# A change to a kernel

A Trainium2 kernel in Tile. Each change is traced through the code before it is run; then its result is given, and at the end why.

## The inputs

From the reference program:

~~~python
D_MODEL = 1024
BATCH = 1
SEQ = 1024
DEPTH = 1
HEAD_DIM = 64
DIL_GROUPS = ((128, 1), (512, 4), (2048, 16))
N_DIL_GROUPS = 3
A_HEADS_PER_GROUP = 4
A_HEADS = N_DIL_GROUPS * A_HEADS_PER_GROUP
A_WIDTH = A_HEADS * HEAD_DIM
A_OUT = A_HEADS_PER_GROUP * HEAD_DIM
SB_HEADS = 8
SB_WIDTH = SB_HEADS * HEAD_DIM
BLOCK = 128
ROPE_THETA = 10000.0
MEM_LEN = 256
X_HEADS = 4
X_HEAD_DIM = 128
X_WIDTH = X_HEADS * X_HEAD_DIM
D_FF = ((8 * D_MODEL // 3 + 127) // 128) * 128
CONV_WIDTH = 3
EPS = 1e-6
IN_COLS = 3 * A_WIDTH + 3 * SB_WIDTH + 2 * D_MODEL
CHUNK = 64
N_META = 16
Q_BLOCK = 128
NEG_INF = -1e30
ROPE_BASE = 10000.0
FOX_HEADS = 8
FOX_HEAD_DIM = D_MODEL // (2 * FOX_HEADS)
FOX_WIDTH = FOX_HEADS * FOX_HEAD_DIM
MLA_HEADS = 8
MLA_NOPE_DIM = 64
MLA_ROPE_DIM = 32
MLA_V_DIM = D_MODEL // (2 * MLA_HEADS)
MLA_Q_RANK = D_MODEL // 4
MLA_KV_RANK = D_MODEL // 8
MLA_QK_DIM = MLA_NOPE_DIM + MLA_ROPE_DIM
MLA_WIDTH = MLA_HEADS * MLA_V_DIM
D_IN = sum(IN_SPLITS)
def setup_inputs(seed=0):
    out = dict(first_inputs(seed))
    for name, value in second_inputs(seed + 1).items():
        if name != "x":
            out[name + "_2"] = value
    return out
def setup_inputs(seed=0):
    import zlib
    import numpy as np
    out = dict(_drawn_inputs(seed))
    spreads = {}
    factors = {'ln_mix_g': 3.94,
     'b_gate': 8.0,
     'ln_x_g': 8.0,
     'ln_mem_g': 8.0,
     'q_norm_2': 6.078,
     'kv_norm_2': 3.896,
     'ln_ffn_g': 5.76,
     'conv_b': 6.079}
    for name, (base, spread) in spreads.items():
        noise = np.random.default_rng([zlib.crc32(name.encode()), seed]).standard_normal(out[name].shape)
        drawn = base * np.exp(spread * noise) if base else spread * noise
        out[name] = __import__('jax').numpy.asarray(drawn.astype(out[name].dtype))
    for name, factor in factors.items():
        out[name] = (out[name] * factor).astype(out[name].dtype)
    return out
~~~

## The kernel

This version passes the check below. Parts that the changes do not touch are left out, as marked.

~~~python
import numpy as np
import concourse.bass as bass
import concourse.tile as tile
from concourse import mybir
from concourse.masks import make_identity
F32 = mybir.dt.float32
F32R = mybir.dt.float32r
BF16 = mybir.dt.bfloat16
AF = mybir.ActivationFunctionType
ALU = mybir.AluOpType
AX = mybir.AxisListType
PSUM = bass.MemoryType.PSUM
ADD, SUB, MUL, MAX = ALU.add, ALU.subtract, ALU.mult, ALU.max
P = 128
T = 1024
NM = 16
L = T + NM
D = 1024
KT = D // P
# ... lines 20 to 22 left out
XBLK = [(b * P, P) for b in range(8)]
LBLK = [(0, NM)] + [(NM + b * P, P) for b in range(8)]
XCH = [(0, 512), (512, 1024)]
LCH = [(0, 272), (272, 656), (656, 1040)]
# ... lines 27 to 44 left out
    def __call__(self, name, bufs=1, side="left", space=None):
# ... lines 46 to 52 left out
    def close(self, *ps):
        for p in ps:
            for i in range(len(self.open) - 1, -1, -1):
                if self.open[i][0] is p:
                    self.open.pop(i)[1].__exit__(None, None, None)
                    break
            else:
                raise KeyError
# ... lines 61 to 63 left out
def build(tc, aps):
    nc = tc.nc
    V, A, G, E = nc.vector, nc.scalar, nc.gpsimd, nc.tensor
    pools = Pools(tc)
    uid = [0]
    def nm(s):
        uid[0] += 1
        return f"{s}_{uid[0]}"
# ... lines 72 to 79 left out
    def dma(out, in_):
        return nc.sync.dma_start(out, in_)
    phase("const")
    C = pools("const")
    small = C.tile([P, NSMALL], F32, name="small")
    dma(small, aps["small"])
    ident = C.tile([P, P], F32, name="ident")
# ... lines 87 to 89 left out
    ones = C.tile([P, P], F32, name="ones")
    V.memset(ones, 1.0)
    def sm(name, i=0, rows=slice(0, P)):
        c, w = SMALL[name]
        return small[rows, c + i:c + i + 1]
# ... lines 95 to 104 left out
    W = pools("weights")
    def stile(w=8):
        return SM.tile([P, w], F32, name=nm("s"), tag=f"s{w}")
# ... lines 108 to 117 left out
        E.matmul(ps, hi, rh, start=start, stop=False)
        E.matmul(ps, hi, rl, start=False, stop=False)
        E.matmul(ps, lo, rh, start=False, stop=stop)
    def proj_steps(src, rhs, chunks, evac, tag="pj", late=None):
        kt = len(rhs)
        w = []
        def step(x, a, b):
            def go():
                if x == 0:
                    w.extend(wload(src, kt * P))
                hi, lo = w
                ps = ptile(tag)
                for k in range(kt):
                    c = slice(k * P, (k + 1) * P)
                    rh, rl = rhs[k]
                    mm3(ps[:, :b - a], hi[:, c], lo[:, c], rh[:, a:b], rl[:, a:b], k == 0, k == kt - 1)
                if late is None:
                    evac(ps[:, :b - a], a, b)
                else:
                    late.append((evac, ps[:, :b - a], a, b))
            return (kt * (b - a) / 4096.0, go)
        return [step(x, a, b) for x, (a, b) in enumerate(chunks)]
    def run(steps):
        for _, go in steps:
            go()
    def proj(*args, **kw):
        run(proj_steps(*args, **kw))
    def weave(main, fill):
        tm, tf = sum(w for w, _ in main) or 1.0, sum(w for w, _ in fill) or 1.0
        dm = df = 0.0
        fill = list(fill)
        for w, go in main:
            go()
            dm += w
            while fill and (df + fill[0][0] / 2) / tf <= dm / tm:
                df += fill[0][0]
                fill.pop(0)[1]()
        run(fill)
    cur = {}
    def psum(name, **bufs):
        if cur:
            pools.close(cur["pool"])
        cur.update(pool=pools(name, space=PSUM), bufs=bufs)
    def ptile(tag):
        return cur["pool"].tile([P, 512], F32, name=nm(tag), tag=tag, bufs=cur["bufs"][tag])
    phase("norms")
    def colsum(ss, blks, out, inv, tag="t"):
        ps = ptile(tag)
        for b, (c0, rows) in enumerate(blks):
            E.matmul(ps[:rows, 2 * b:2 * b + 2], ss[:, c0:c0 + rows], ones[:, 0:2], start=True, stop=True)
        nb = len(blks)
        v = ps[:, :2 * nb].rearrange("p (b t) -> p b t", t=2)[:, :, 0]
        if blks[0][1] < P:
            r0 = blks[0][1]
            V.memset(out[:, 0:1], 1.0)
            V.tensor_scalar(out[:r0, 0:1], v[:r0, 0:1], inv, None, MUL)
            V.tensor_scalar(out[:, 1:nb], v[:, 1:nb], inv, None, MUL)
        else:
            V.tensor_scalar(out[:, :nb], v, inv, None, MUL)
    def rsqrt(out, v, nb):
        t = stile(16)
        s = stile(16)
        V.tensor_scalar(v, v, EPS, None, ADD)
        A.activation(s[:, :nb], v, AF.Sqrt)
        V.reciprocal(out, s[:, :nb])
        V.tensor_tensor(t[:, :nb], out, out, MUL)
        V.tensor_tensor(t[:, :nb], t[:, :nb], v, MUL)
        V.tensor_scalar(t[:, :nb], t[:, :nb], -0.5, 1.5, MUL, ADD)
        V.tensor_tensor(out, out, t[:, :nb], MUL)
    def rowbc(row, r, blks, dpool, tag="t"):
        per = []
        grp = []
        n = 0
        for b, (_, w) in enumerate(blks):
            if n + w > 512:
                per.append(grp)
                grp, n = [], 0
            grp.append((b, n, w))
            n += w
        per.append(grp)
        o = 0
        for grp in per:
            ps = ptile(tag)
            for (b, n, w) in grp:
                dg = dpool.tile([P, P], F32, name=nm("dg"), tag="dg", bufs=3)
                V.tensor_scalar(dg[:w, :w], ident[:w, :w], r[:w, b:b + 1], None, MUL)
                E.matmul(ps[:, n:n + w], ones[:w, :], dg[:w, :w], start=True, stop=True)
            tot = grp[-1][1] + grp[-1][2]
            A.copy(row[:, o:o + tot], ps[:, :tot])
            o += tot
    def sq_acc(ss, src, first, dpool, tag="sq", n=T, eng=V):
        if first:
            A.activation(ss, src, AF.Square)
        else:
            sq = dpool.tile([P, n], F32, name=nm("sq"), tag=tag, bufs=2)
            A.activation(sq, src, AF.Square)
            eng.tensor_tensor(ss, ss, sq, ADD)
    def hl_scale(hi, lo, src, scale):
        A.activation(hi, src, AF.Copy, scale=scale)
        V.scalar_tensor_tensor(lo, src, scale, f(hi), MUL, SUB)
    def hl(hi, lo, src, eng=V):
        A.copy(hi, src)
        eng.tensor_tensor(lo, src, f(hi), SUB)
    turn = {"n": 0, "by": "AV"}
# ... lines 222 to 232 left out
    def split_q(qA, qB, src, va, vb, scale=None):
# ... lines 234 to 250 left out
    def to_tokens(vt, src, blks):
        j = 0
        while j < len(blks):
# ... lines 254 to 256 left out
            for i in range(n):
                c0, w = blks[j + i]
# ... lines 259 to 261 left out
    def ev_v(vt, blks, ps, a, b, scale, pool):
# ... lines 263 to 267 left out
        js = [j for j, (c0, w) in enumerate(blks) if a <= c0 < b]
        to_tokens(vt[:, js[0]:js[-1] + 1, :], t, [(blks[j][0] - a, blks[j][1]) for j in js])
    def tpv(items, o, pool):
# ... lines 271 to 274 left out
        for g0 in range(0, len(items), 4):
# ... lines 276 to 282 left out
            for x, (pa, rows, va, h) in enumerate(grp):
                E.matmul(o[64 * h:64 * h + 64, :], va, at[:rows, x * P:(x + 1) * P],
                         start=h not in seen, stop=last[h] == g0 + x)
                seen[h] = 1
    class Bufs:
        def __init__(self, pool, **bufs):
            self.bufs = {}
            self.add(pool, **bufs)
        def add(self, pool, **bufs):
            self.pool = pool
            self.bufs.update((t, (pool, n)) for t, n in bufs.items())
        def tile(self, shape, dt, name, tag):
            pool, n = self.bufs.get(tag, (self.pool, 1))
# ... lines 296 to 302 stand in the diff
    psum("psA", pj=2, s=3, t=2, o=1)
    U = pools("u1")
    rbc = U.tile([P, T], F32, name="rbc")
    u = []
    rcol = C.tile([P, 8], F32, name="rcol")
    SET0 = pools("set0", side="right")
    ATF_ = pools("atf", side="right")
    ATF = Bufs(ATF_, at=3, f=3)
    RAW_ = pools("raw", side="right")
    RAW = Bufs(RAW_, raw=6)
# ... lines 313 to 321 left out
    acc = [ptile("pj"), ptile("pj"), ptile("s"), ptile("s")]
    for k in range(KT):
        xt = N1.tile([P, T], F32, name=nm("x"), tag="x", bufs=6)
# ... lines 325 to 340 left out
    def raw_proj(wi):
        raw, par = raw_tiles()
        st = proj_steps(w1[wi], u, XCH, lambda ps, a, b: A.copy(raw[:, a:b], ps))
# ... lines 344 to 366 left out
    SET1 = pools("set1", side="right")
    PW_ = pools("pw", side="right")
    PW = Bufs(PW_, P=4)
# ... lines 370 to 380 left out
    def dil_proj(mt, tl, pre=None):
        g = mt // 2
        dil = (1, 4, 16)[g]
        pv_, pc_ = perm(g)
        steps = []
        q = pre[0] if pre else raw_proj(mt)
        k = pre[1] if pre else raw_proj(6 + mt)
        if not pre:
            steps += q[2]
        def q2():
            tl.extend(set_tiles(mt))
            rope_a(q[0], q[1])
            split_q(tl[0], tl[1], q[0], pv_, pc_)
        steps.append((0.01, q2))
        if not pre:
            steps += k[2]
        def k2():
            rope_a(k[0], k[1])
            split_k(tl[2], tl[3], tl[4], k[0], pv_, pc_)
            dup_k(tl[2], tl[3])
        steps.append((0.01, k2))
        vf = []
        def evv(ps, a, b):
            if not vf:
                vf.append(RAW.tile([P, T], F32, nm("raw"), "raw"))
            out = vf[0][:, a:b] if g == 0 else pc_(vf[0])[:, :, a // dil:b // dil]
            V.tensor_tensor(out, pv_(ps), pv_(rbc[:, a:b]), MUL)
        steps += proj_steps(w1[12 + mt], u, XCH, evv)
        steps.append((0.05, lambda: to_tokens(tl[5], vf[0], XBLK)))
        return steps
    def dil_attn(mt, tl):
        g = mt // 2
        st = {}
        def block(i):
            qA, qB, kA, kB, kl, vt = tl
# ... lines 416 to 423 left out
            pr = PW.tile([P, 2, 256], F32, nm("P"), "P")
            mx, ng = stile(2), stile(2)
# ... lines 426 to 436 left out
            for h in range(2):
                A.activation(pr[:, h, :n], pr[:, h, :n], AF.Exp, scale=0.125, bias=ng[:, h:h + 1],
                             accum_out=stats[:, 1, hs + h, i:i + 1])
# ... lines 440 to 442 left out
            if i % 4 == 3:
                t = ATF.tile([P, 512], F32, nm("f"), "f")
                A.copy(t, o)
                dma(scratch["uA"][mt * P:(mt + 1) * P, (i - 3) * P:(i + 1) * P], t)
        return [(1.0, lambda i=i: block(i)) for i in range(8)]
    def stick_proj(p, tl):
        steps = []
        def evq(ps, a, b):
            if not tl:
                tl.extend(set_tiles(p))
            split_q(tl[0], tl[1], ps, same, cols(a, b))
        steps += proj_steps(w1[18 + p], u, XCH, evq)
        def evk(ps, a, b):
            t = ATF.tile([P, 512], F32, nm("f"), "f")
            V.tensor_tensor(t, ps, rbc[:, a:b], MUL)
            split_k(tl[2], tl[3], tl[4], t, same, cols(a, b))
        steps += proj_steps(w1[22 + p], u, XCH, evk)
        steps.append((0.01, lambda: dup_k(tl[2], tl[3])))
        steps += proj_steps(w1[26 + p], u, XCH, lambda ps, a, b: ev_v(tl[5], XBLK, ps, a, b, rbc, ATF))
        return steps
    tl = []
    run(dil_proj(0, tl, first))
    for mt in range(6):
        nx = []
        if mt < 5:
            weave(dil_attn(mt, tl), dil_proj(mt + 1, nx))
        else:
            weave(dil_attn(mt, tl), stick_proj(0, nx))
        tl = nx
    for s_ in range(2):
        ps = ptile("t")
        E.transpose(ps[:96, :P], stats[:, s_].rearrange("p h b -> p (h b)"), ident)
        t = ATF.tile([96, P], F32, nm("stt"), "f")
        A.copy(t, ps[:96, :P])
        dma(scratch["st"][s_ * 96:(s_ + 1) * 96, :], t)
    pools.close(PW_, SET1, RAW_)
    phase("comb")
    TYH = pools("yh")
    PS_ = pools("pst", side="right")
    PST = Bufs(PS_, P=4)
    phase("stick")
    SET1 = pools("set1b", side="right")
    sets[1] = SET1
    TM = pools("comb", side="right")
    stv = scratch["st"].rearrange("(s g j b) t -> s g j (b t)", s=2, g=3, j=4)
    st2 = scratch["st2"].rearrange("(s g j) t -> s g j t", s=2, g=3)
    ml = [[None] * 3, [None] * 3]
    for g in (1, 2, 0):
        for s_ in range(2):
            t = TM.tile([32, P], F32, name=nm("ml"))
            if g == 0:
                dma(t, scratch["st"][s_ * 96:s_ * 96 + 32, :])
# ... lines 495 to 521 left out
    for p in range(2):
        acc = TY.tile([P, T], F32, name=nm("yacc"), tag="yacc", bufs=1)
        for g in range(3):
            ua = TY.tile([P, T], F32, name=nm("ua"), tag="ua", bufs=1)
            wb = TY.tile([P, T], F32, name=nm("wb"), tag="wb", bufs=1)
            mt = 2 * g + p
# ... lines 528 to 539 left out
    TG_ = pools("gates", side="right")
    TG = Bufs(TG_, gt=3)
    def stick_attn(p, tl):
        st = {}
        def block(i):
            qA, qB, kA, kB, kl, vt = tl
# ... lines 546 to 550 left out
            for h in range(2):
                q, kk, r = ((qA, kA), (qB, kB))[h] + (HEADS[h],)
                pr = PST.tile([P, T + 16], F32, nm("P"), "P")
                G.memset(pr[:, n:n + 1], 1.0)
                qs = slice(i * P, (i + 1) * P)
                for (a, b) in pieces(n):
                    ps = ptile("s")
                    E.matmul(ps[:, :b - a], q[:, qs], kk[:, a:b], start=True, stop=False)
                    E.matmul(ps[:, :b - a], q[r, qs], kl[r, a:b], start=False, stop=b < n)
                    if b == n:
                        E.matmul(ps[:, b - a - P:b - a], identb, m_strict, start=False, stop=True)
                    A.activation(pr[:, a:b], ps[:, :b - a], AF.Sigmoid, scale=nrc[:, i:i + 1])
                rev = pr[:, 0:n][:, ::-1]
                V.tensor_tensor_scan(rev, rev, rev, 1.0, MUL, ALU.bypass)
                V.tensor_tensor(pr[:, 0:n], pr[:, 1:n + 1], pr[:, 0:n], SUB)
                pt.append(pr)
            tpv([(pt[h][:, j * P:(j + 1) * P], P, vt[:, j, 64 * h:64 * h + 64], h)
                 for j in range(i + 1) for h in range(2)], o[:, (i % 4) * P:(i % 4 + 1) * P], ATF)
            if i % 4 == 3 and p == 3:
                if i == 3:
                    oh.append((TBO.tile([P, T], F32R, name=nm("ohh")), TBO.tile([P, T], F32R, name=nm("ohl"))))
                c = slice((i - 3) * P, (i + 1) * P)
                hl(oh[3][0][:, c], oh[3][1][:, c], o)
            elif i % 4 == 3:
                t = ATF.tile([P, 512], F32, nm("f"), "f")
                A.copy(t, o)
                dma(scratch["oB"][p * P:(p + 1) * P, (i - 3) * P:(i + 1) * P], t)
        return [(1.0 + i, lambda i=i: block(i)) for i in range(8)]
    def gate_steps(m):
        g = {}
        def ev(key, col):
            def go(ps, a, b):
                if key not in g:
                    g[key] = TG.tile([P, T], F32, nm("gt"), "gt")
                t = g[key][:, a:b]
                V.tensor_tensor(t, ps, rbc[:, a:b], MUL)
                A.activation(t, t, AF.Tanh, scale=0.5, bias=hb[:, col:col + 1])
            return go
        def evy(ps, a, b):
            t = g["a"][:, a:b]
            V.scalar_tensor_tensor(t, t, 1.0, ps, ADD, MUL)
        steps = proj_steps(w1[38 + m], u, XCH, ev("b", 8 + m))
        steps.append((0.01, lambda: dma(scratch["tb"][m * P:(m + 1) * P, :], g["b"])))
        steps += proj_steps(w1[30 + m], u, XCH, ev("a", m))
        steps += proj_steps(aps["w_branch_a"][m], yh, XCH, evy)
        steps.append((0.01, lambda: dma(scratch["mixA"][m * P:(m + 1) * P, :], g["a"])))
        return steps
    for p in range(3):
        nx = []
        fill = stick_proj(p + 1, nx)
        for m in ((), (0, 1, 2, 3), (4, 5, 6, 7))[p]:
            fill += gate_steps(m)
        weave(stick_attn(p, tl), fill)
        tl = nx
    pools.close(TG_, TYH, U)
    phase("mem")
    NMEM = 256
    TXM = pools("mem")
    kx = TXM.tile([P, 2, 4, NMEM], F32R, name="kx")
    vx = TXM.tile([P, 2, 512], F32, name="vx")
    kvx = scratch["kvx"].rearrange("(a p) n -> a p n", p=P)
    mem = {}
    def mem_norm():
        mt_ = TXM.tile([P, KT, NMEM], F32, name="mem")
        dma(mt_, aps["memT"].rearrange("(k p) t -> p k t", p=P))
        umh = TXM.tile([P, KT, NMEM], F32R, name="umh")
        uml = TXM.tile([P, KT, NMEM], F32R, name="uml")
        ssm = TXM.tile([P, NMEM], F32, name="ssm")
        for k in range(KT):
            hl_scale(umh[:, k], uml[:, k], mt_[:, k], sm("ln_mem_g", k))
            sq_acc(ssm, mt_[:, k], k == 0, TXM, n=NMEM)
        v = stile(16)
        rm = stile(16)
        rmb = TXM.tile([P, NMEM], F32, name="rmb")
        colsum(ssm, XBLK[:2], v[:, :2], 1.0 / D)
        rsqrt(rm[:, :2], v[:, :2], 2)
        rowbc(rmb, rm, XBLK[:2], TXM)
        mem["r"] = rmb
        mem["u"].extend((umh[:, k], uml[:, k]) for k in range(KT))
    mem["u"] = [None] * 0
    class Lazy:
        def __len__(self):
            return KT
        def __getitem__(self, k):
            return mem["u"][k]
    def mem_k(j):
        def ev(ps, a, b):
            t = TXM.tile([P, NMEM], F32, name=nm("kf"), tag="kf", bufs=2)
            V.tensor_tensor(t, ps, mem["r"], MUL)
            hl(kx[:, 0, j], kx[:, 1, j], t)
        return proj_steps(aps["w_xkv"][j], Lazy(), [(0, NMEM)], ev)
    def mem_v(j):
        def ev(ps, a, b):
            t = TXM.tile([P, NMEM], F32, name=nm("kf"), tag="kf", bufs=2)
            V.tensor_tensor(t, ps, mem["r"], MUL)
            p2 = ptile("t")
            for c in range(2):
                E.transpose(p2[:, c * P:(c + 1) * P], t[:, c * P:(c + 1) * P], ident)
            A.copy(vx[:, :, j * P:(j + 1) * P], p2[:, :256].rearrange("p (c d) -> p c d", c=2))
        return proj_steps(aps["w_xkv"][4 + j], Lazy(), [(0, NMEM)], ev)
    TBO = pools("oh")
    oh = []
    def oh_step(k):
        def go():
            t = TBO.tile([P, T], F32, name=nm("of"), tag="of", bufs=1)
            dma(t, scratch["oB"][k * P:(k + 1) * P, :])
            a_, b_ = TBO.tile([P, T], F32R, name=nm("ohh")), TBO.tile([P, T], F32R, name=nm("ohl"))
            hl(a_, b_, t)
            oh.append((a_, b_))
        return [(0.01, go)]
    for j in range(3):
        run(oh_step(j))
    TB = pools("brb")
    fill = [(0.01, mem_norm)]
    for j in range(4):
        fill += mem_k(j) + mem_v(j)
    def mem_out():
        for x in range(2):
            dma(kvx[x], f(kx)[:, x].rearrange("p j n -> p (j n)"))
        dma(kvx[2], vx.rearrange("p c d -> p (c d)"))
    fill.append((0.01, mem_out))
    weave(stick_attn(3, tl), fill)
    pools.close(SET1, PS_, ATF_, SET0)
    phase("mix")
    MIX = pools("mix", side="right")
    mix = []
    for m in range(8):
        ma = TB.tile([P, T], F32, name=nm("ma"), tag="ma", bufs=2)
        tb = TB.tile([P, T], F32, name=nm("tb"), tag="tb", bufs=2)
        dma(ma, scratch["mixA"][m * P:(m + 1) * P, :])
        dma(tb, scratch["tb"][m * P:(m + 1) * P, :])
        a_, b_ = MIX.tile([P, T], F32R, name=nm("mh")), MIX.tile([P, T], F32R, name=nm("ml"))
        def evy(ps, a, b):
            V.scalar_tensor_tensor(tb[:, a:b], tb[:, a:b], 1.0, ps, ADD, MUL)
            V.tensor_tensor(tb[:, a:b], tb[:, a:b], ma[:, a:b], ADD)
            hl_scale(a_[:, a:b], b_[:, a:b], tb[:, a:b], 0.5)
        proj(aps["w_branch_b"][m], oh, XCH, evy)
        mix.append((a_, b_))
    pools.close(TB, TBO, TXM)
    phase("wout")
    psum("psB", pj=6, t=2)
    H = pools("h")
    h = [H.tile([P, L], F32, name=nm("h"), tag="h", bufs=8)[:, :T] for _ in range(KT)]
    def new_u(name, w=T):
        U = pools(name)
        return U, [(U.tile([P, w], F32R, name=nm("uh")), U.tile([P, w], F32R, name=nm("ul")))
                   for _ in range(KT)]
    UX, ux = new_u("ux")
    TN = pools("tn")
    ss = TN.tile([P, T], F32, name=nm("ss"))
    for m in range(8):
        dma(h[m], aps["xT"][m * P:(m + 1) * P, :])
        proj(aps["w_out"][m], mix, XCH,
             lambda ps, a, b: V.tensor_tensor(h[m][:, a:b], ps, h[m][:, a:b], ADD))
        hl_scale(*ux[m], h[m], sm("ln_x_g", m))
        sq_acc(ss, h[m], m == 0, TN)
    phase("cross")
    psum("psC", pj=2, s=3, t=2, o=1)
# ... lines 709 to 727 left out
                q.extend((TX.tile([P, T], F32R, nm("qh"), "qh"), TX.tile([P, T], F32R, nm("ql"), "ql")))
            hl(q[0][:, a:b], q[1][:, a:b], ps)
        return proj_steps(aps["w_xq"][hd], ux, XCH, ev)
    def cross_attn(hd, q):
        def half(c):
            qh, ql = q
            pr4 = []
            for i2 in range(2):
                ps = ptile("s")
                pr = TP.tile([P, 2, NMEM], F32, nm("P"), "P")
# ... lines 738 to 746 left out
                for i1 in range(2):
                    A.activation(pr[:, i1], ps[:, i1 * NMEM:(i1 + 1) * NMEM], AF.Exp,
                                 scale=xsc[:, i + i1:i + i1 + 1], bias=mx[:, i1:i1 + 1],
                                 accum_out=ls[:, i1:i1 + 1])
# ... lines 751 to 770 left out
    TP = Bufs(TP_, P=5, at=3)
# ... lines 772 to 779 left out
    TN = pools("tn2")
# ... lines 781 to 790 left out
    TFA = Bufs(TFA_, ah=6, al=6)
    TF_ = pools("mlp", side="right")
    TF = Bufs(TF_, ut=2)
    cw = SMALL["conv_w"][0]
    parts = [(0, 4), (4, 8), (8, 12), (12, 17), (17, 22)]
    def up(mt, late=None):
# ... lines 797 to 821 left out
    for ev, ps, a, b in late:
        ev(ps, a, b)
    for (f0, f1) in parts:
        act = []
        for j in range(f0, f1):
# ... lines 827 to 830 left out
            a_ = TFA.tile([P, T], F32R, nm("ah"), "ah")
            b_ = TFA.tile([P, T], F32R, nm("al"), "al")
            hl(a_, b_, cg)
            act.append((a_, b_))
        if f1 == NFF:
            pools.close(TC_, TF_, RB, UF)
            U2, u2 = new_u("u2", L)
            TN = pools("tn3")
# ... lines 839 to 845 left out
        for m in range(8):
            proj(aps["w_down"][m, :, f0 * P:f1 * P], act, XCH,
                 lambda ps, a, b: V.tensor_tensor(h[m][:, a:b], ps, h[m][:, a:b], ADD))
            if f1 == NFF:
                uh_, ul_ = u2[m]
                hg = TN.tile([P, T], F32, name=nm("hg"), tag="hg", bufs=2)
# ... lines 852 to 858 left out
    B2 = pools("b2", side="right")
    rhob = B2.tile([P, L], F32, name="rhob")
    krh = B2.tile([P, L], F32R, name="krh")
    XC2 = [(NM + a, NM + b) for a, b in XCH]
    TGF_ = pools("foxf", side="right")
    TG = Bufs(TGF_, f=4)
    def fox_proj(p, tl, late=None):
        steps = []
        def evq(ps, a, b):
            if not tl:
                tl.extend(H.tile([P, T], F32R, name=nm("q"), tag="h", bufs=8) for _ in range(2))
            t = TG.tile([P, 512], F32, nm("f"), "f")
            V.tensor_tensor(t, ps, rhob[:, a:b], MUL)
            split_q(tl[0], tl[1], t, same, cols(a - NM, b - NM), scale=0.125)
# ... lines 873 to 881 left out
        def evv(ps, a, b):
            if a == 0:
                tl.append(TG.tile([P, 9, P], F32, nm("vt"), "vt"))
            ev_v(tl[5], LBLK, ps, a, b, rhob, TG)
        steps += proj_steps(w2[8 + p], u2, LCH, evv)
        def evg(ps, a, b):
            if a == NM:
                for hh in range(2):
                    t = H.tile([P, L], F32, name=nm("bias"), tag="h", bufs=8)
                    dma(t, scratch["cum"][2 * p + hh:2 * p + hh + 1, :].broadcast_to([P, L]))
                    tl.append(t)
                tl.append(TG.tile([P, T], F32, nm("gt"), "gt"))
            ev_gate(tl[8][:, a - NM:b - NM], ps, a, b, TG)
        steps += proj_steps(w2[12 + p], u2, XC2, evg)
        return steps
    def ev_gate(g_, ps, a, b, pool):
        t = pool.tile([P, 512], F32, nm("f"), "f")
# ... lines 899 to 908 stand in the diff
    run(proj_steps(w2[19], u2, LCH, lambda ps, a, b: V.tensor_tensor(kf[:, a:b], ps, rhob[:, a:b], MUL),
                   late=late))
    tl = []
    fp = fox_proj(0, tl, late)
    run(fp[:2])
    r4 = C.tile([P, 9], F32, name="r4")
    rx = C.tile([P, 9], F32, name="rx")
    rho = C.tile([P, 9], F32, name="rho")
    v = stile(16)
    v2 = stile(16)
    XB = LBLK[1:]
    V.memset(r4[:, 0:1], 1.0)
    colsum(ss, XB, v[:, :8], 1.0 / D)
    colsum(ss2, LBLK, v2[:, :9], 1.0 / D)
    rsqrt(r4[:, 1:9], v[:, :8], 8)
    V.tensor_tensor(v2[:, :9], v2[:, :9], r4, MUL)
    V.tensor_tensor(v2[:, :9], v2[:, :9], r4, MUL)
    rsqrt(rx, v2[:, :9], 9)
    V.tensor_tensor(rho, rx, r4, MUL)
# ... lines 928 to 934 stand in the diff
    t32 = TK.tile([32, L], F32, name="t32")
    V.tensor_tensor(kr, kf[0:32], tr[0:32], MUL)
    V.tensor_tensor(t32, kf[32:64], tr[32:64], MUL)
    V.tensor_tensor(kr, kr, t32, ADD)
    A.copy(krh[0:32], kr)
    V.tensor_tensor(krh[32:64], kr, f(krh)[0:32], SUB)
    lr = slice(64, 72)
    lg = TK.tile([P, L], F32, name="lg")
    e1 = TK.tile([P, L], F32, name="e1")
    V.tensor_scalar(lg[lr], kf[lr], sm("b_f_2", 0, lr), None, ADD)
    V.scalar_tensor_tensor(e1[lr], lg[lr], -1.0, lg[lr], MUL, MAX)
    A.activation(e1[lr], e1[lr], AF.Exp, scale=-1.0)
    A.activation(e1[lr], e1[lr], AF.Ln, bias=1.0)
    V.tensor_scalar(lg[lr], lg[lr], 0.0, None, ALU.min)
    V.tensor_tensor(lg[lr], e1[lr], lg[lr], SUB)
    V.tensor_tensor_scan(e1[lr], lg[lr], lg[lr], 0.0, ADD, ALU.bypass)
    dma(scratch["cum"], e1[lr])
    pools.close(TK, TN)
    TG_ = pools("fox", side="right")
    TG.add(TG_, kA=2, kB=2, kl=1, vt=2, P=5, at=3, gt=1)
    phase("fox")
    def fox_attn(p, tl):
        st = {}
        def block(i):
            qA, qB, kA, kB, kl, vt = tl[:6]
            bias, gt = tl[6:8], tl[8]
# ... lines 961 to 966 left out
            for hh in range(2):
                q, kk, r = ((qA, kA), (qB, kB))[hh] + (HEADS[hh],)
                pr = TG.tile([P, L], F32, nm("P"), "P")
                mx, ng = stile(4), stile(2)
                qs = slice(i * P, (i + 1) * P)
                for x, (a, b) in enumerate(pcs):
# ... lines 973 to 975 left out
                    if b == n:
                        E.matmul(ps[:, b - a - P:b - a], identb, m_causal, start=False, stop=True)
                    V.tensor_tensor_reduce(out=pr[:, a:b], in0=ps[:, :b - a], in1=bias[hh][:, a:b], op0=ADD,
                                           op1=MAX, scale=1.0, scalar=-3e38, accum_out=mx[:, x:x + 1])
                V.tensor_reduce(ng[:, 0:1], mx[:, :len(pcs)], AX.X, MAX, negate=True)
                A.activation(pr[:, :n], pr[:, :n], AF.Exp, bias=ng[:, 0:1], accum_out=ng[:, 1:2])
                V.reciprocal(ng[:, 1:2], ng[:, 1:2])
                V.tensor_scalar(pr[:, :n], pr[:, :n], ng[:, 1:2], None, MUL)
                pt.append(pr)
            tpv(pv_items(pt, vt, i), o[:, (i % 4) * P:(i % 4 + 1) * P], TG)
            if i % 4 == 3:
                t = TG.tile([P, 512], F32, nm("f"), "f")
                c = slice((i - 3) * P, (i + 1) * P)
                V.scalar_tensor_tensor(t, o, 0.5, gt[:, c], MUL, MUL)
                dma(scratch["oF"][p * P:(p + 1) * P, c], t)
        return [(1.3 + i, lambda i=i: block(i)) for i in range(8)]
    def pv_items(pt, vt, i):
# ... lines 993 to 1004 stand in the diff
            dma(scratch["mg"][(x - 3) * P:(x - 2) * P, a - NM:b - NM], g_)
        return proj_steps(w2[17 + x], u2, XC2, evm)
    turn["by"] = "AAV"
    run(fp[2:])
    for p in range(3):
        nx = []
        fill = fox_proj(p + 1, nx)
        for x in ((0, 1), (2, 3), (4, 5, 6))[p]:
            fill += side_proj(x)
        weave(fox_attn(p, tl), fill)
        tl = nx
    pools.close(U2)
    phase("mla")
    TQ = pools("lat")
    def tq(s, dt=F32R, w=T):
        return TQ.tile([P, w], dt, name=nm(s), tag="tq", bufs=8)
    cs = [tq("csq", F32) for _ in range(2)]
    cq = [(tq("cqh"), tq("cql")) for _ in range(2)]
    ckh, ckl = tq("ckh", w=L), tq("ckl", w=L)
# ... lines 1024 to 1071 stand in the diff
                kl = H.tile([P, L], F32R, name=nm("kl"), tag="h", bufs=8)
                r0 = 64 if hh == 0 else 0
                for x in range(2):
                    dma(f(kh)[r0 + 32 * x:r0 + 32 * x + 32], f(krh)[0:32])
                    dma(f(kl)[r0 + 32 * x:r0 + 32 * x + 32], f(krh)[32:64])
                tl.append((kh, kl))
# ... lines 1078 to 1086 stand in the diff
            ev_v(tl[4], LBLK, ps, a, b, None, fp_)
        steps += proj_steps(aps["w_ukv"][4 + p], ck, LCH, evv)
        return steps
    nx = []
# ... lines 1091 to 1098 stand in the diff
            vt = tl[4]
# ... lines 1100 to 1108 stand in the diff
            o = st["o"]
            n = NM + P * (i + 1)
# ... lines 1111 to 1119 stand in the diff
                    ps = ptile("s")
                    w = b - a
                    mm3(ps[:, :w], qh[:, qs], ql[:, qs], kh[:, a:b], kl[:, a:b], True, True)
                    z0 = 640 - w if b == n else 0
# ... lines 1124 to 1143 stand in the diff
        def tile(self, shape, dt, name, tag):
# ... lines 1145 to 1198 stand in the diff
    for k in range(8):
        raw = W.tile([P, D], F32, name=nm("wr"), tag="wr", bufs=2)
        dma(raw, aps["w_out_2"][k * P:(k + 1) * P, :])
        if k < 2:
            a_ = W.tile([P, D], F32R, name=nm("wh"), tag="wh", bufs=2)
            b_ = W.tile([P, D], F32R, name=nm("wl"), tag="wl", bufs=2)
        else:
            a_, b_ = TW.tile([P, D], F32R, name=nm("woh")), TW.tile([P, D], F32R, name=nm("wol"))
        hl(a_, b_, raw)
        ws.append((a_, b_))
    gpb = TO.tile([P, D], F32, name="gpb")
    dma(gpb, aps["norm_post_2"].broadcast_to([P, D]))
    for b in range(8):
        xt = TO.tile([P, D], F32, name=nm("xt"), tag="xt", bufs=2)
        dma(xt, scratch["x2t"][b * P:(b + 1) * P, :])
        y = TO.tile([P, D], F32, name=nm("y"), tag="y", bufs=2)
        sq = TO.tile([P, 512], F32, name=nm("sq"), tag="sq", bufs=2)
        st = stile(4)
        pss = []
        for n in range(2):
            ps = ptile("pj")
# ... lines 1220 to 1242 left out
def layouts(inp):
# ... lines 1244 to 1254 left out
    fq, fk, fv, fl, fg, cq, ckv, kr, mg = np.split(w, cut[:-1], axis=1)
# ... lines 1256 to 1258 left out
    tl = []
# ... lines 1260 to 1263 left out
    out["w_uq"] = _tiles(np.concatenate(tl, axis=1))
# ... lines 1265 to 1288 left out
    rk = np.concatenate([c, c, -sn, sn], axis=0).astype(np.float32)
# ... lines 1290 to 1308 left out
    aps = {n: nc.dram_tensor(n, a.shape, F32, kind="ExternalInput").ap() for n, a in arrays.items()}
# ... lines 1310 to 1314 left out
~~~

## The check

Each version is built for the chip and then run in the instruction-level simulator with its race detector on. The run must end, and the outputs must be finite and agree with the reference within bounds. A version can fail by a data race, a semaphore race, a deadlock, NaN or inf, wrong values, a read of memory that it has not written, or a refusal by the build. The simulator fills memory that was never written with NaN and refuses most reads of bytes that still belong to an earlier tile. Tile gives a tile its slot at its first write; tiles of one tag take their slots in the order in which the code first writes them, while other ready work may be reordered; a deadlock over slots is found when the kernel is built.

## Change 1, to the kernel above

~~~diff
--- before.py
+++ after.py
@@ -296,7 +296,7 @@
             return pool.tile(shape, dt, name=name, tag=tag, bufs=n)
     scratch = {n: tc.dram_tile([s, w], F32, name=n) for n, s, w in (
         ("oB", 512, T), ("mixA", D, T), ("tb", D, T), ("uA", 768, T), ("st", 96 * 2, P), ("st2", 24, T),
-        ("wA", 12, T), ("hg", D, T), ("x2t", T, D), ("oF", 512, T), ("cum", 8, L), ("kvx", 3 * P, 1024),
+        ("wA", 12, T), ("hg", D, T), ("x2t", T, D), ("oF", 512, T), ("oM", 384, T), ("cum", 8, L), ("kvx", 3 * P, 1024),
         ("mg", 512, T), ("cq", 256, T), ("ckv", P, L))}
     w1, w2 = aps["w_in"], aps["w_in_2"]
     phase("norm1")
@@ -899,10 +899,23 @@
         V.tensor_tensor(t, ps, rhob[:, a:b], MUL)
         A.activation(g_, t, AF.Tanh, scale=0.5)
         V.scalar_tensor_tensor(g_, g_, 1.0, t, ADD, MUL)
-    def ev_rho(dst, ps, a, b, pool):
+    def ev_rho(dst, sums, ps, a, b, pool):
+        n = b - a
         t = pool.tile([P, 512], F32, nm("f"), "f")
-        V.tensor_tensor(t[:, :b - a], ps, rhob[:, a:b], MUL)
-        dma(dst, t[:, :b - a])
+        V.tensor_tensor(t[:, :n], ps, rhob[:, a:b], MUL)
+        dma(dst, t[:, :n])
+        sq = pool.tile([P, 512], F32, nm("fs"), "f")
+        A.activation(sq[:, :n], t[:, :n], AF.Square)
+        js = [j for j, (c0, w) in enumerate(LBLK) if a <= c0 < b]
+        ps = ptile("t")
+        for j in js:
+            c0, w = LBLK[j]
+            E.matmul(ps[:w, 2 * j:2 * j + 2], sq[:, c0 - a:c0 - a + w], ones[:, 0:2], start=True, stop=True)
+        v = ps[:, :18].rearrange("p (b t) -> p b t", t=2)[:, :, 0]
+        if js[0] == 0:
+            V.tensor_copy(sums[:NM, 0:1], v[:NM, 0:1])
+            js = js[1:]
+        V.tensor_copy(sums[:, js[0]:js[-1] + 1], v[:, js[0]:js[-1] + 1])
     TK = pools("kr")
     kf = TK.tile([P, L], F32, name="kf")
     late = []
@@ -928,7 +941,7 @@
     rowbc(rhob, rho, LBLK, TN)
     for ev, ps, a, b in late:
         ev(ps, a, b)
-    psum("psE", pj=2, s=3, t=2, o=1)
+    psum("psE", pj=2, s=2, t=3, o=1)
     tr = TK.tile([64, L], F32, name="tr")
     dma(tr, aps["ropeK"])
     kr = TK.tile([32, L], F32, name="kr")
@@ -993,12 +1006,26 @@
         items = [(pt[hh][:, 0:P], NM, vt[:NM, 0, 64 * hh:64 * hh + 64], hh) for hh in range(2)]
         return items + [(pt[hh][:, NM + j * P:NM + (j + 1) * P], P, vt[:, 1 + j, 64 * hh:64 * hh + 64], hh)
                         for j in range(i + 1) for hh in range(2)]
+    lsum = C.tile([P, 3, 9], F32, name="lsum")
+    rq = C.tile([P, 8], F32, name="rq")
+    rk = C.tile([P, 9], F32, name="rk")
+    V.memset(lsum[:, 2, 0:1], 1.0)
+    def lat_factors():
+        V.tensor_tensor(lsum[:, 0], lsum[:, 0], lsum[:, 1], ADD)
+        v = stile(16)
+        v2 = stile(16)
+        V.tensor_scalar(v[:, :8], lsum[:, 0, 1:9], 1.0 / 256, None, MUL)
+        V.tensor_scalar(v2[:, :9], lsum[:, 2], 1.0 / P, None, MUL)
+        rsqrt(rk, v2[:, :9], 9)
+        rsqrt(rq, v[:, :8], 8)
+        V.tensor_scalar(rq, rq, 96.0 ** -0.5, None, MUL)
     def side_proj(x):
         if x < 2:
             return proj_steps(w2[16 + x], u2, XC2, lambda ps, a, b: ev_rho(
-                scratch["cq"][x * P:(x + 1) * P, a - NM:b - NM], ps, a, b, TG))
+                scratch["cq"][x * P:(x + 1) * P, a - NM:b - NM], lsum[:, x], ps, a, b, TG))
         if x == 2:
-            return proj_steps(w2[18], u2, LCH, lambda ps, a, b: ev_rho(scratch["ckv"][:, a:b], ps, a, b, TG))
+            return proj_steps(w2[18], u2, LCH, lambda ps, a, b: ev_rho(
+                scratch["ckv"][:, a:b], lsum[:, 2], ps, a, b, TG)) + [(0.01, lat_factors)]
         def evm(ps, a, b):
             g_ = TG.tile([P, 512], F32, nm("mg"), "f")
             ev_gate(g_, ps, a, b, TG)
@@ -1024,48 +1051,36 @@
     ck = [(ckh, ckl)]
     QS0 = pools("qs0")
     TQt = pools("latt")
-    rq = C.tile([P, 8], F32, name="rq")
+    def rows_of(r, blks):
+        out = []
+        while blks:
+            n = 4 if blks[0][1] == P else 3
+            ps = ptile("t")
+            c = blks[0][0]
+            for j, (c0, w) in enumerate(blks[:n]):
+                dg = TQt.tile([P, P], F32, name=nm("dg"), tag="dg", bufs=3)
+                V.tensor_scalar(dg[:w, :w], ident[:w, :w], r(c0)[:w], None, MUL)
+                E.matmul(ps[:, c0 - c:c0 - c + w], ones[:w, :], dg[:w, :w], start=True, stop=True)
+            out.append((ps, c, c0 + w))
+            yield out[-1]
+            blks = blks[n:]
     def lat_norm():
+        ckf = TQt.tile([P, L], F32, name="ckf")
+        dma(ckf, scratch["ckv"])
         for hh in range(2):
             dma(cs[hh], aps["ropeQ"][hh])
-        ckf = TQt.tile([P, L], F32, name="ckf")
-        ssk = TQt.tile([P, L], F32, name="ssk")
-        ssq = TQt.tile([P, T], F32, name="ssq")
-        dma(ckf, scratch["ckv"])
-        A.activation(ssk, ckf, AF.Square)
+        for ps, a, b in rows_of(lambda c: rk[:, (c + P - NM) // P:(c + P - NM) // P + 1], LBLK):
+            V.scalar_tensor_tensor(ckf[:, a:b], ckf[:, a:b], sm("kv_norm_2", 0), ps[:, :b - a], MUL, MUL)
+            hl(ckh[:, a:b], ckl[:, a:b], ckf[:, a:b])
         for m in range(2):
-            t = TQt.tile([P, T], F32, name=nm("cqf"), tag="cqf", bufs=1)
+            t = TQt.tile([P, T], F32, name=nm("cqf"), tag="cqf", bufs=2)
             dma(t, scratch["cq"][m * P:(m + 1) * P, :])
             hl_scale(*cq[m], t, sm("q_norm_2", m))
-            if m == 0:
-                A.activation(ssq, t, AF.Square)
-            else:
-                A.activation(t, t, AF.Square)
-                V.tensor_tensor(ssq, ssq, t, ADD)
-        v = stile(16)
-        v2 = stile(16)
-        rk = stile(16)
-        colsum(ssk, LBLK, v2[:, :9], 1.0 / P)
-        rsqrt(rk[:, :9], v2[:, :9], 9)
-        rowbc(ssk, rk, LBLK, TQt)
-        V.scalar_tensor_tensor(ckf, ckf, sm("kv_norm_2", 0), ssk, MUL, MUL)
-        hl(ckh, ckl, ckf)
-        colsum(ssq, XBLK, v[:, :8], 1.0 / 256)
-        rsqrt(rq, v[:, :8], 8)
-        V.tensor_scalar(rq, rq, 96.0 ** -0.5, None, MUL)
+        for ps, a, b in rows_of(lambda c: rq[:, c // P:c // P + 1], XBLK):
+            for hh in range(2):
+                V.tensor_tensor(cs[hh][:, a:b], cs[hh][:, a:b], ps[:, :b - a], MUL)
     def lat_proj(p, tl, qp, vp, fp_):
         steps = []
-        def evq(hh):
-            def go(ps, a, b):
-                if a == 0:
-                    tl.append((qp.tile([P, T], F32R, name=nm("qh"), tag=f"qh{hh}"),
-                               qp.tile([P, T], F32R, name=nm("ql"), tag=f"ql{hh}")))
-                t = fp_.tile([P, 512], F32, nm("f"), "f")
-                V.tensor_tensor(t, ps, cs[hh][:, a:b], MUL)
-                hl(tl[hh][0][:, a:b], tl[hh][1][:, a:b], t)
-            return go
-        for hh in range(2):
-            steps += proj_steps(aps["w_uq"][2 * p + hh], cq, XCH, evq(hh))
         def kdup():
             for hh in range(2):
                 kh = H.tile([P, L], F32R, name=nm("kh"), tag="h", bufs=8)
@@ -1078,9 +1093,20 @@
         steps.append((0.01, kdup))
         def evk(ps, a, b):
             for hh in range(2):
-                kh, kl = tl[2 + hh]
+                kh, kl = tl[hh]
                 hl(kh[HEADS[hh], a:b], kl[HEADS[hh], a:b], ps[HEADS[hh]])
         steps += proj_steps(aps["w_ukv"][p], ck, LCH, evk)
+        def evq(hh):
+            def go(ps, a, b):
+                if a == 0:
+                    tl.append((qp.tile([P, T], F32R, name=nm("qh"), tag=f"qh{hh}"),
+                               qp.tile([P, T], F32R, name=nm("ql"), tag=f"ql{hh}")))
+                t = fp_.tile([P, 512], F32, nm("f"), "f")
+                V.tensor_tensor(t, ps, cs[hh][:, a:b], MUL)
+                hl(tl[2 + hh][0][:, a:b], tl[2 + hh][1][:, a:b], t)
+            return go
+        for hh in range(2):
+            steps += proj_steps(aps["w_uq"][2 * p + hh], cq, XCH, evq(hh))
         def evv(ps, a, b):
             if a == 0:
                 tl.append(vp.tile([P, 9, P], F32, nm("vt"), "vt"))
@@ -1091,8 +1117,13 @@
     weave(fox_attn(3, tl), [(0.2, lat_norm)] + lat_proj(0, nx, QS0, TG, TG))
     tl = nx
     pools.close(TQt)
-    OM = pools("om")
-    om = []
+    LP = pools("latp")
+    turnP = [0]
+    def p_tile():
+        turnP[0] += 1
+        if turnP[0] % 7 < 5:
+            return TG.tile([P, L], F32, nm("P"), "P")
+        return LP.tile([P, L], F32, name=nm("P"), tag="P", bufs=2)
     def lat_attn(p, tl):
         st = {}
         def block(i):
@@ -1100,9 +1131,7 @@
             if i == 0:
                 st["mg"] = TG.tile([P, T], F32, nm("mg"), "gt")
                 dma(st["mg"], scratch["mg"][p * P:(p + 1) * P, :])
-                if p < 3:
-                    om.append(OM.tile([P, T], F32, name=nm("om")))
-                else:
+                if p == 3:
                     of3.extend(tq("of") for _ in range(2))
             if i % 4 == 0:
                 st["o"] = ptile("o")
@@ -1111,9 +1140,9 @@
             pt = []
             pcs = pieces(n)
             for hh in range(2):
-                qh, ql = tl[hh]
-                kh, kl = tl[2 + hh]
-                pr = TG.tile([P, L], F32, nm("P"), "P")
+                kh, kl = tl[hh]
+                qh, ql = tl[2 + hh]
+                pr = p_tile()
                 mx, ng = stile(4), stile(2)
                 qs = slice(i * P, (i + 1) * P)
                 for x, (a, b) in enumerate(pcs):
@@ -1124,20 +1153,18 @@
                     V.tensor_tensor_reduce(out=pr[:, a:b], in0=ps[:, :w], in1=m_lat[:, z0:z0 + w], op0=ADD,
                                            op1=MAX, scale=1.0, scalar=-3e38, accum_out=mx[:, x:x + 1])
                 V.tensor_reduce(ng[:, 0:1], mx[:, :len(pcs)], AX.X, MAX, negate=True)
-                V.tensor_tensor(ng[:, 0:1], ng[:, 0:1], rq[:, i:i + 1], MUL)
-                A.activation(pr[:, :n], pr[:, :n], AF.Exp, scale=rq[:, i:i + 1], bias=ng[:, 0:1],
-                             accum_out=ng[:, 1:2])
+                A.activation(pr[:, :n], pr[:, :n], AF.Exp, bias=ng[:, 0:1], accum_out=ng[:, 1:2])
                 V.reciprocal(ng[:, 1:2], ng[:, 1:2])
                 V.tensor_scalar(pr[:, :n], pr[:, :n], ng[:, 1:2], None, MUL)
                 pt.append(pr)
             tpv(pv_items(pt, vt, i), o[:, (i % 4) * P:(i % 4 + 1) * P], TG)
             if i % 4 == 3:
                 c = slice((i - 3) * P, (i + 1) * P)
+                t = TG.tile([P, 512], F32, nm("f"), "f")
+                V.scalar_tensor_tensor(t, o, 0.5, st["mg"][:, c], MUL, MUL)
                 if p < 3:
-                    V.scalar_tensor_tensor(om[p][:, c], o, 0.5, st["mg"][:, c], MUL, MUL)
+                    dma(scratch["oM"][p * P:(p + 1) * P, c], t)
                 else:
-                    t = TG.tile([P, 512], F32, nm("f"), "f")
-                    V.scalar_tensor_tensor(t, o, 0.5, st["mg"][:, c], MUL, MUL)
                     hl(of3[0][:, c], of3[1][:, c], t)
         return [(1.3 + i, lambda i=i: block(i)) for i in range(8)]
     class KSlots:
@@ -1145,54 +1172,50 @@
             return TG.tile(shape, dt, name, "kA" if tag[-1] == "0" else "kB")
     of = [None] * 8
     of3 = []
-    def of_fox(k):
+    def of_spilt(k):
         def go():
-            if k < 2:
+            if k >= 4:
+                a_, b_ = (tq("of") for _ in range(2))
+            elif k < 2:
                 a_, b_ = (H.tile([P, T], F32R, name=nm("of"), tag="h", bufs=8) for _ in range(2))
             else:
                 a_, b_ = (QS0.tile([P, T], F32R, name=nm("of"), tag=f"q{x}{k - 2}") for x in "hl")
             for a, b in XCH:
                 t = TG.tile([P, 512], F32, nm("f"), "f")
-                dma(t, scratch["oF"][k * P:(k + 1) * P, a:b])
+                dma(t, scratch["oF" if k < 4 else "oM"][k % 4 * P:(k % 4 + 1) * P, a:b])
                 hl(a_[:, a:b], b_[:, a:b], t)
             of[k] = (a_, b_)
-        return [(1.0, go)]
-    def of_lat(k):
-        def go():
-            a_, b_ = (tq("of") for _ in range(2))
-            hl(a_, b_, om[k])
-            of[4 + k] = (a_, b_)
-        return [(1.0, go)]
+        return [(0.1, go)]
     def x2t_step(b, g):
         def go():
-            hgb = TG.tile([P, 512], F32, nm("hgb"), "f")
+            hgb = LP.tile([P, 512], F32, name=nm("hgb"), tag="hgb", bufs=2)
             dma(hgb.rearrange("p (k t) -> p k t", k=4),
                 scratch["hg"].rearrange("(k p) t -> p k t", p=P)[:, 4 * g:4 * g + 4, b * P:(b + 1) * P])
             ps = ptile("t")
             for x in range(4):
                 E.transpose(ps[:, x * P:(x + 1) * P], hgb[:, x * P:(x + 1) * P], ident)
-            xt = TG.tile([P, 512], F32, nm("x2"), "f")
+            xt = LP.tile([P, 512], F32, name=nm("x2"), tag="x2", bufs=2)
             A.activation(xt, ps, AF.Copy, scale=r4[:, 1 + b:2 + b])
             dma(scratch["x2t"][b * P:(b + 1) * P, g * 512:(g + 1) * 512], xt)
-        return [(1.0, go)]
+        return [(0.1, go)]
     for p in range(4):
         nx = []
         if p < 3:
             fill = lat_proj(p + 1, nx, QS0 if p % 2 else KSlots(), TG, TG)
+            for x in range((0, 8, 16, 16)[p], (8, 16, 16)[p]):
+                fill.insert(2 * (x % 8), x2t_step(x // 2, x % 2)[0])
         else:
             fill = []
             for k in range(4):
-                fill += of_fox(k)
+                fill += of_spilt(k)
                 if k < 3:
-                    fill += of_lat(k)
-                for x in range(4 * k, 4 * k + 4):
-                    fill += x2t_step(x // 2, x % 2)
+                    fill += of_spilt(4 + k)
         weave(lat_attn(p, tl), fill)
         tl = nx
     of[7] = tuple(of3)
     phase("out2")
     psum("psF", pj=8)
-    pools.close(OM, TG_, TGF_, B2)
+    pools.close(LP, TG_, TGF_, B2)
     TW = pools("wo", side="right")
     TO = pools("out")
     ws = []
~~~

### Trace

1. The hunks in order.
 - Scratch gains `"oM"`, 384 x T, in DRAM.
 - `ev_rho` gains `sums`. It allocates a second `"f"` tile `sq` and one PSUM tile of tag `"t"`, and writes block sums of squares into columns of `sums`.
 - `psE` goes from s=3, t=2 to s=2, t=3.
 - `lsum` [P,3,9], `rq` and `rk` go into pool C. A memset covers `lsum[:, 2, 0:1]`, and `lat_factors` is added.
 - `side_proj` passes `lsum[:, x]`, and `lat_factors` follows x == 2.
 - `rows_of` replaces colsum and rowbc in `lat_norm`, and `cs` is now scaled by `rq`.
 - `lat_proj` puts kdup and evk before evq, so `tl` is re-indexed.
 - Pool `latp` replaces `om`, and `p_tile` splits the P tiles over two pools.
 - `lat_attn` drops the rq scaling and stores to `oM`.
 - `of_spilt` and the moved `x2t_step` close the change.

2. `ev_rho` chunks. Does each chunk start and end on a block? LBLK starts are 0, 16, 144, 272, 400, 528, 656, 784, 912. XC2 is (16,528) and (528,1040), so js is 1..4 and then 5..8. LCH is (0,272), (272,656), (656,1040), so js is 0..2, 3..5, 6..8. The slices `sq[:, c0 - a:c0 - a + w]` end at n in every case, with n at most 512. For the first chunk of x = 0, the matmuls write columns 2 to 9 and the copy reads columns 2, 4, 6, 8. No PSUM column is read that its own tile has not had written. Each block is one matmul with start=True, so the Trainium skill's PSUM page has bits cleared but no data, and nothing accumulates. Operands are fp32 in SBUF, and VectorE takes a single PSUM input.

3. Which bytes of `lsum` get written? Row x = 2 has column 0 memset to 1.0, then rows 0..15 overwritten by `V.tensor_copy(sums[:NM, 0:1], v[:NM, 0:1])`, then columns 1..8. That row is full. Rows x = 0 and 1 go through XC2, where js[0] is 1 and then 5, so `if js[0] == 0` is never taken. The copies `sums[:, js[0]:js[-1] + 1]` fill columns 1..4 and 5..8. Column 0 of `lsum[:, 0]` and of `lsum[:, 1]` receives no write: the only memset is `V.memset(lsum[:, 2, 0:1], 1.0)`.

4. Is that column read? `V.tensor_tensor(lsum[:, 0], lsum[:, 0], lsum[:, 1], ADD)` spans all nine columns of both rows, column 0 included. It therefore reads two never-written fp32 values in each of 128 partitions. C is opened at the start as the first pool and nothing printed closes it; `lsum` is a new tile with its own name and, by default, its own tag. The simulator holds NaN in such bytes, and the add reads them. No schedule avoids it, since no instruction anywhere writes those bytes first.

5. Does the NaN reach an output? The next line takes `lsum[:, 0, 1:9]`, which skips column 0. So `rq` is finite and the final numbers are untouched. The fault is the read itself.

6. `psE` holds 2+2+3+1 = 8 banks, the whole PSUM. In `lat_attn` each `"s"` tile is consumed by its own reduce before the next piece needs more than two. The corresponding fox lines are partly left out.

7. `rows_of(LBLK)`. The groups are blocks 0..2 (0 to 272, n = 3), 3..6 (272 to 784, 512 columns) and 7..8 (784 to 1040). The index (c + 112) // 128 gives 0 at c = 0, 1 at 16 and 2 at 144. XBLK gives two groups of 512. No group exceeds a bank. `rk` and `rq` are written in the fill for p = 1, since side_proj 0 and 1 run in p = 0 and 2 in p = 1, and `lat_norm` runs in p = 3.

8. Factors. `cs` times `rq` scales q before the matmul, which replaces `scale=rq` in Exp. The mask is now added after scaling rather than before, and the positive rq had only scaled it. The mask's constant is left out.

9. `tl` order. kdup appends two (kh, kl), evq appends two (qh, ql) and evv appends vt. `lat_attn` reads `tl[hh]`, `tl[2 + hh]` and `tl[4]`, and evk uses `tl[hh]`; all agree. H has eight slots: the running attention holds four and kdup takes four that the attention before it released.

10. Slots and space. Could P tiles wait on each other? `turnP % 7 < 5` sends five of seven to TG (P=5) and two to LP (bufs=2), so reuse comes after seven, well beyond the two live per block. LP is 2x4160 + 2x2048 + 2x2048 = 16512 bytes. It sits where the closed old TQt took 4160+4160+4096+4096+1536 = 18048 bytes, and the new TQt is 4160+8192+1536 = 13888 bytes. C grows by under 200 bytes; its other total cannot be formed.

11. Tail. `oM` rows p = 0..2 are stored before p = 3 reads them through `k % 4 * P`, as a tracked DRAM dependency. tq has eight slots, for six of_spilt tiles and two of3 tiles, after cs, cq and ck are finished. QS0 serves lat 0 and 2, so its tags are free in p = 3. The x2t steps cover x = 0..15 once, and an insert past the list end appends.

12. Weighing. Slots, layout and arithmetic hold on the printed lines. One fault is certain on every schedule: `lat_factors` adds column 0 of `lsum[:, 0]` and `lsum[:, 1]`, which nothing wrote. The forecast is a stop at that add for a read of never-written memory. If it is reported by value instead, it would show as NaN on the way. If neither is checked at an unused element, the version would pass.

Verdict before the run: it reads memory that it has not written, or goes out of bounds (chance of passing: 15 in 100).

### Result

The version read memory that it had not written, or went out of bounds.

~~~text
RuntimeError: Attempt to read data for sbuf tensor lsum_13714 (id: 1540) accessed memory that's partially uninitialized
~~~

## Trying a fix

Steps 3 and 4 found this fault: the message names `lsum_13714`, the tile `lsum`, and "partially uninitialized" fits column 0 of rows 0 and 1, read by the first add of `lat_factors`. The repair narrows that add to columns 1 to 8, the only ones that `rq` takes.

~~~diff
--- before.py
+++ after.py
@@ -1012,5 +1012,5 @@
     V.memset(lsum[:, 2, 0:1], 1.0)
     def lat_factors():
-        V.tensor_tensor(lsum[:, 0], lsum[:, 0], lsum[:, 1], ADD)
+        V.tensor_tensor(lsum[:, 0, 1:9], lsum[:, 0, 1:9], lsum[:, 1, 1:9], ADD)
         v = stile(16)
         v2 = stile(16)
~~~

The add now reads exactly the columns that the copies of x = 0 and 1 filled in two chunks each, and `lsum[:, 2]` is full through its memset and copies. No tile, slot or byte is added. The remaining risk is a second fault that the stop hid: the `"f"` tiles shared by more users, or the mask added after scaling. The trace found those sound on the printed lines. Chance of passing: 82 in 100.

The patched version passed the check.

The pass confirms that no other fault the check catches lay behind the stop; the patched version was not run on a chip. The patch cures the fault: the add now skips the unwritten bytes, and it adds no order and gives up no part of the change. A memset over `lsum[:, :, 0:1]` would also mend it. "The trace found those sound" is too wide: no step counts the `"f"` tiles, and step 8 left the mask's constant open.

## Why change 1 failed

The rule comes from the check's statement, which lists a read of memory that the version has not written: such a read by a VectorE add fails, whether or not the result is used. Before the change, `colsum` filled each column that `lat_norm` then read: `v[:, :8]` from XBLK, and `v2[:, :9]` from LBLK with its own memset of column 0. On a chip the wider add would take leftover bits into column 0 only, and later code skips that column (not run on a chip).

The trace in hindsight. The forecast was right. Step 3 decided it, by running the XC2 blocks through `js`; step 4 found the reader and step 5 the unused result.

The first run settles the doubt left in step 12: the read itself is refused, even though its result is unused, so neither a later NaN report nor a pass came about. Since that run stopped there, no NaN write was shown. Steps 6 and 8 rested partly on left-out lines (the fox piece loop and the mask constant). Step 1 is wrong in one point: `rows_of` takes over only the work of `rowbc` in `lat_norm`. The column sums that `colsum` formed there now come from `ev_rho`, and `lat_factors` applies their scale factors.

To carry over. When per-block results move into a shared table whose rows are filled from different chunk lists, list the columns each row's writer reaches and compare them with every whole-row read, even where later code ignores the extra column.
